# A change to a kernel

A Trainium2 kernel in Tile for eight cores. Each change is traced through the code before it is run; then its result is given, and at the end why.

## The inputs

From the reference program:

~~~python
D_MODEL = 1024
BATCH = 1
SEQ = 512
DEPTH = 1
DEC_BATCH = 1
DEC_SEQ = 256
PAST_LEN = 128
GRID_W = 64
EPS = 1e-6
POOL_WIDTH = D_MODEL // 2
POOL_WINDOWS = (2, 4, 8, 16)
POOL_GROUPS = len(POOL_WINDOWS)
POOL_GROUP_DIM = POOL_WIDTH // POOL_GROUPS
HEAD_DIM = 64
N_Q_HEADS = 8
N_KV_HEADS = 2
GQA_GROUP = N_Q_HEADS // N_KV_HEADS
ATTN_WIDTH = N_Q_HEADS * HEAD_DIM
KV_WIDTH = N_KV_HEADS * HEAD_DIM
MIX_WIDTH = POOL_WIDTH + ATTN_WIDTH
IN_WIDTH = POOL_WIDTH + ATTN_WIDTH + 2 * KV_WIDTH
ROPE_HALF = HEAD_DIM // 2
ROPE_THETA = 10000.0
ATTN_SCALE = 1.0 / math.sqrt(HEAD_DIM)
Q_BLOCK = 128
PEER_HEADS = 8
PEER_NKEYS = 128
PEER_EXPERTS = PEER_NKEYS * PEER_NKEYS
PEER_KEY_DIM = 256
PEER_HALF = PEER_KEY_DIM // 2
PEER_TOPK = 16
PEER_CHUNK = 128
kernel_name = "hymba_pool_gqa_peer_encoder"
_drawn_inputs = setup_float32
def setup_float32(seed: int = 0) -> dict:
    key = jax.random.key(0)
    ks = jax.random.split(key, 15)
    f32 = jnp.float32
    nrm = lambda k, shape, s: jax.random.normal(k, shape, f32) * s
    return {
        "x_prompt": nrm(ks[0], (BATCH, SEQ, D_MODEL), 1.0),
        "x_sample": nrm(ks[1], (DEC_BATCH, DEC_SEQ, D_MODEL), 1.0),
        "norm1_g": 1.0 + nrm(ks[2], (DEPTH, D_MODEL), 0.02),
        "w_in": nrm(ks[3], (DEPTH, D_MODEL, IN_WIDTH), D_MODEL ** -0.5),
        "pool_w": nrm(ks[4], (DEPTH, POOL_GROUPS, POOL_GROUP_DIM, POOL_GROUP_DIM), POOL_GROUP_DIM ** -0.5),
        "pool_scale": 1.0 + nrm(ks[5], (DEPTH, POOL_WIDTH), 0.02),
        "q_norm_g": 1.0 + nrm(ks[6], (DEPTH, HEAD_DIM), 0.02),
        "k_norm_g": 1.0 + nrm(ks[7], (DEPTH, HEAD_DIM), 0.02),
        "w_out": nrm(ks[8], (DEPTH, MIX_WIDTH, D_MODEL), MIX_WIDTH ** -0.5),
        "norm2_g": 1.0 + nrm(ks[9], (DEPTH, D_MODEL), 0.02),
        "peer_wq": nrm(ks[10], (DEPTH, D_MODEL, PEER_HEADS * PEER_KEY_DIM), D_MODEL ** -0.5),
        "peer_subkeys": nrm(ks[11], (DEPTH, PEER_HEADS, 2, PEER_NKEYS, PEER_HALF), PEER_HALF ** -0.5),
        "peer_u": nrm(ks[12], (DEPTH, PEER_EXPERTS, D_MODEL), D_MODEL ** -0.5),
        "peer_v": nrm(ks[13], (DEPTH, PEER_EXPERTS, D_MODEL), PEER_HEADS ** -0.5),
    }
def setup_float32(seed=0):
    import zlib
    import numpy as np
    out = dict(_drawn_inputs(seed))
    spreads = {}
    factors = {'norm1_g': 2.779, 'pool_scale': 8.216, 'q_norm_g': 8.0, 'k_norm_g': 8.0, 'norm2_g': 21.362}
    for name, (base, spread) in spreads.items():
        noise = np.random.default_rng([zlib.crc32(name.encode()), seed]).standard_normal(out[name].shape)
        drawn = base * np.exp(spread * noise) if base else spread * noise
        out[name] = __import__('jax').numpy.asarray(drawn.astype(out[name].dtype))
    for name, factor in factors.items():
        out[name] = (out[name] * factor).astype(out[name].dtype)
    return out
def setup_inputs():
    return {k: jnp.asarray(v).astype(jnp.bfloat16) for k, v in setup_float32(0).items()}
~~~

## The kernel

This version passes the check below. Parts that the changes do not touch are left out, as marked.

~~~python
import numpy as np
from concourse import mybir, bass
F32 = mybir.dt.float32
F16 = mybir.dt.float16
BF16 = mybir.dt.bfloat16
I32 = mybir.dt.int32
ALU = mybir.AluOpType
ACTF = mybir.ActivationFunctionType
AX = mybir.AxisListType
GROUPS = [list(range(8))]
NC = 8
PP, SS = 64, 32
T = PP + SS
EPS = 1e-6
WINDOWS = (2, 4, 8, 16)
STAIR = ((0, 1, 16), (1, 2, 8), (2, 4, 5), (4, 8, 3), (8, 16, 1))
NCAND = sum((a1 - a0) * n for a0, a1, n in STAIR)
def input_shard_spec():
    chip = ("core_a", "core_b", "hbm")
    return {
        "peer_wq": (None, None, chip),
        "peer_subkeys": (None, chip, None, None, None),
        "peer_u": (None, chip, None),
        "peer_v": (None, chip, None),
    }
def rope_tables():
    inv = 1.0 / (10000.0 ** (np.arange(0, 32, 2, dtype=np.float32) / 32))
    tab = np.zeros((NC, T, 128), np.float32)
    for c in range(NC):
        pos = np.concatenate([PP * c + np.arange(PP), SS * c + np.arange(SS)])
        row, col = (pos // 64).astype(np.float32), (pos % 64).astype(np.float32)
        ar, ac = row[:, None] * inv, col[:, None] * inv
        cos = np.concatenate([np.cos(ar), np.cos(ar), np.cos(ac), np.cos(ac)], 1)
        sin = np.concatenate([-np.sin(ar), np.sin(ar), -np.sin(ac), np.sin(ac)], 1)
        tab[c] = np.concatenate([cos, sin], 1)
    return tab
def band_tables():
    tab = np.zeros((NC, 128, 4, T), np.float32)
    for c in range(NC):
        for n, own, base_row, halo_row, col0 in ((512, PP, 0, T, 0), (256, SS, PP, T + 16, PP)):
            start = own * c
            where = {start + i: base_row + i for i in range(own)}
            for i in range(8):
                if start - 8 + i >= 0:
                    where[start - 8 + i] = halo_row + i
                if start + own + i < n:
                    where[start + own + i] = halo_row + 8 + i
            for g, w in enumerate(WINDOWS):
                for i in range(own):
                    t = start + i
                    lo, hi = max(t - w // 2, 0), min(t + w - w // 2, n)
                    for s in range(lo, hi):
                        tab[c, where[s], g, col0 + i] += 1.0 / (hi - lo)
                    tab[c, base_row + i, g, col0 + i] -= 1.0
    return tab.astype(np.float16)
def const_table():
    tab = np.zeros((NC, 128, 192 + 128), np.float32)
    tab[:, :, 0:192] = band_tables().reshape(NC, 128, 4 * T).view(np.float32)
    tab[:, 0:T, 192:320] = rope_tables()
    return tab
def bc(ap, shape, axis):
    return ap.unsqueeze(axis).to_broadcast(shape)
def kernel(tc, ins, outs):
    nc = tc.nc
    v, s, g, pe, sp = nc.vector, nc.scalar, nc.gpsimd, nc.tensor, nc.sync
    const_d = nc.inline_tensor(const_table(), name="const_tab")
    id16_d = nc.inline_tensor(np.eye(128, dtype=np.float16), name="id16_tab")
    xp, xs_in = ins["x_prompt"], ins["x_sample"]
    w_in, w_out, wq = ins["w_in"], ins["w_out"], ins["peer_wq"]
    pool_w, sk, u, vv = ins["pool_w"], ins["peer_subkeys"], ins["peer_u"], ins["peer_v"]
    from contextlib import ExitStack
    with ExitStack() as es:
        cp = es.enter_context(tc.sbuf_pool(name="const", bufs=1))
        big = es.enter_context(tc.sbuf_pool(name="big", bufs=1))
        pa = es.enter_context(tc.psum_pool(name="psA", bufs=2))
        pb = es.enter_context(tc.psum_pool(name="psB", bufs=4))
        kvP_all = big.tile([128, 2, NC, PP], F16, name="kvP_all")
        kvS_all = big.tile([128, 2, NC, SS], F16, name="kvS_all")
        xnP_all = big.tile([128, NC, 8, PP], F16, name="xnP_all")
        xnS_all = big.tile([128, NC, 8, SS], F16, name="xnS_all")
        sel = big.tile([128, 3, T], F16, name="sel")
        G_all = [big.tile([128, NC, 256], F16, name=f"G_all{j}") for j in range(6)]
        rcv = [big.tile([128, NC, 128], F16, name=f"rcv{j}") for j in range(6)]
# ... lines 84 to 89 left out
        sems = iter(cc.sems)
        def send(dst_ap, src_ap, **pat):
            sem = next(sems)
            n = cc.remote_dma_broadcast_einops(dst_ap, src_ap, remote_sem=sem, **pat)
            return lambda: cc.wait_inc(sem, n, acquire=[dst_ap])
        id16t = cp.tile([128, 128], F16, name="id16t")
        s.dma_start(out=id16t[:], in_=id16_d[:])
        id16 = id16t[:]
        grow = cp.tile([20, 128], BF16, name="grow")
        for i, (nm, n) in enumerate((("norm1_g", 8), ("norm2_g", 8), ("pool_scale", 4))):
            s.dma_start(out=grow[8 * i:8 * i + n, :], in_=ins[nm][0, :].rearrange("(k p) -> k p", p=128))
        s.preload_act_table_set("natural_log_exp_and_others")
        x = cp.tile([128, 1024], BF16, name="x")
        pid = sp.partition_id()
        sp.dma_start(out=x[0:PP, :], in_=xp[0, bass.ds(pid * PP, PP), :])
        sp.dma_start(out=x[PP:T, :], in_=xs_in[0, bass.ds(pid * SS, SS), :])
        wA = big.tile([128, 8, 1280], BF16, name="wA", tag="wA")
        wi_r = w_in[0].rearrange("(k p) n -> p k n", p=128)
        sp.dma_start(out=wA[:, :, 1024:1280], in_=wi_r[:, :, 1024:1280])
        for i in range(4):
            sp.dma_start(out=wA[:, 2 * i:2 * i + 2, 512:1024], in_=wi_r[:, 2 * i:2 * i + 2, 512:1024])
        qkg = cp.tile([T, 2, 64], BF16, name="qkg")
        g.dma_start(out=qkg[:, 1, :], in_=ins["k_norm_g"][0, :].partition_broadcast(T))
        g.dma_start(out=qkg[:, 0, :], in_=ins["q_norm_g"][0, :].partition_broadcast(T))
        pid = g.partition_id()
        ctab = cp.tile([128, 320], F32, name="ctab")
        g.dma_start(out=ctab[:], in_=const_d[bass.ds(pid, 1), :, :].rearrange("o p f -> (o p) f"))
        band = ctab[:, 0:192].bitcast(F16).rearrange("p (w f) -> p w f", w=4)
        rope = ctab[0:T, 192:320]
        left, right = (pid + 7) % 8, (pid + 1) % 8
        xh = cp.tile([32, 1024], BF16, name="xh")
        g.dma_start(out=xh[0:8, :], in_=xp[0, bass.ds(left * PP + PP - 8, 8), :])
        g.dma_start(out=xh[8:16, :], in_=xp[0, bass.ds(right * PP, 8), :])
        g.dma_start(out=xh[16:24, :], in_=xs_in[0, bass.ds(left * SS + SS - 8, 8), :])
        g.dma_start(out=xh[24:32, :], in_=xs_in[0, bass.ds(right * SS, 8), :])
        pw = cp.tile([128, 4, 128], BF16, name="pw")
        g.dma_start(out=pw[:], in_=pool_w[0].rearrange("g i o -> i g o"))
        u_r = u[0].rearrange("(a p) d -> p a d", p=128)
        uR = []
# ... lines 129 to 131 left out
        uR += [rcv[j][:].rearrange("p r f -> p (r f)").bitcast(BF16) for j in range(4)]
        def load_u(eng, i):
            if i < 6:
                f = G_all[i][:].rearrange("p r f -> p (r f)").bitcast(BF16).rearrange("p (a d) -> p a d", a=2)
                eng.dma_start(out=f, in_=u_r[:, 2 * i:2 * i + 2, :])
            else:
                for a in (2 * i, 2 * i + 1):
                    eng.dma_start(out=uR[a], in_=u_r[:, a, :])
        load_u(sp, 0)
        wB = big.tile([128, 8, 1024], BF16, name="wB", tag="wB")
        wo_r = w_out[0].rearrange("(k p) n -> p k n", p=128)
        wqt = big.tile([128, 8, 256], BF16, name="wqt")
        skR = big.tile([128, 2, 128], BF16, name="skR")
        eps = cp.tile([128, 1], F32, name="eps")
        v.memset(eps[:], EPS)
        ln64 = cp.tile([128, 1], F32, name="ln64")
        v.memset(ln64[:], -4.1588830833596715)
        ones = cp.tile([128, 128], BF16, name="ones")
        v.memset(ones[:], 1.0)
        idb = cp.tile([128, 128], BF16, name="idb")
        idf = cp.tile([128, 128], F32, name="idf")
        iota8 = cp.tile([128, 128, 8], F16, name="iota8")
        iotai = cp.tile([128, 4, 128], I32, name="iotai")
        uT = [big.tile([128, 8, 128], BF16, name=f"uT{a}") for a in range(16)]
        skT = big.tile([128, 2, 128], BF16, name="skT")
        half = [0]
        def fill(eng, n=1):
            for _ in range(n):
                a, h = divmod(half[0], 2)
                if a == 16:
                    return
                pt = pb.tile([128, 4, 128], BF16, name="ptu", tag="b")
                for k in range(4):
                    pe.transpose(pt[:, k, :], uR[a][:, (4 * h + k) * 128:(4 * h + k + 1) * 128], idb[:])
                (s.copy if eng is s else v.tensor_copy)(uT[a][:, 4 * h:4 * h + 4], pt[:])
                half[0] += 1
        x1s = cp.tile([128, T, 8], F32, name="x1s")
        xnTP = cp.tile([128, 8, PP], F16, name="xnTP")
        xnTS = cp.tile([128, 8, SS], F16, name="xnTS")
        kvT = [cp.tile([128, 2, n], F16, name=f"kvT{n}") for n in (PP, SS)]
        with tc.sbuf_pool(name="mixer", bufs=1) as mp:
            pg = pb.tile([128, 20], BF16, name="pg", tag="b")
            v.tensor_copy(idb[:], id16)
            pe.transpose(pg[:], grow[:], idb[0:20, 0:20])
            gT = cp.tile([128, 20], F32, name="gT")
            v.tensor_copy(gT[:], pg[:])
            g1, g2, psc = gT[:, 0:8], gT[:, 8:16], gT[:, 16:20]
            hT = []
            for i in (0, 1):
                xT = pb.tile([128, 4, T], F32, name="xT", tag="b")
                for k in range(4):
                    pe.matmul(xT[:, k, :], x[0:T, (4 * i + k) * 128:(4 * i + k + 1) * 128], id16[0:T, 0:T], start=True, stop=True)
                h = mp.tile([128, 4, T], F16, name=f"hT{i}")
                v.tensor_tensor(h[:], xT[:], bc(g1[:, 4 * i:4 * i + 4], [128, 4, T], 2), ALU.mult)
                hT.append(h)
            junk = mp.tile([128, 1024], BF16, name="junk")
            ss1 = mp.tile([T, 1], F32, name="ss1")
            s.activation(junk[0:T, :], x[0:T, :], ACTF.Square, accum_out=ss1[:])
            L1 = mp.tile([T, 1], F32, name="L1")
            s.activation(L1[:], ss1[:], ACTF.Ln, scale=1.0 / 1024, bias=eps[0:T, :])
            rsq = mp.tile([T, 1], F32, name="rsq")
            s.activation(rsq[:], L1[:], ACTF.Exp, scale=-1.0, bias=ln64[0:T, :])
            rs1 = mp.tile([T, 1], F32, name="rs1")
            s.activation(rs1[:], L1[:], ACTF.Exp, scale=-0.5)
            lrs = mp.tile([T, 1], F32, name="lrs")
            v.tensor_scalar(lrs[:], L1[:], -0.5, None, ALU.mult)
            tabs = [mp.tile([T, 2, 64], F32, name=f"tabs{i}") for i in (0, 1)]
            def make_tabs(i, sc):
                v.scalar_tensor_tensor(tabs[i][:, 0, :], rope[:, 0:64], sc, qkg[:, i, :], ALU.mult, ALU.mult)
                for b in (0, 1):
                    f = lambda ap, bb: ap.rearrange("p (c b f) -> p c b f", c=2, b=2)[:, :, bb, :]
                    v.scalar_tensor_tensor(f(tabs[i][:, 1, :], b), f(rope[:, 64:128], b), sc, f(qkg[:, i, :], 1 - b),
                                           ALU.mult, ALU.mult)
            make_tabs(1, 1.0)
            make_tabs(0, 0.125)
            zK = pb.tile([T, 256], F32, name="zK", tag="b")
            for k in range(8):
                pe.matmul(zK[:], hT[k // 4][:, k % 4, :], wA[:, k, 1024:1280], start=k == 0, stop=k == 7)
            def rope_parts(z, nh, ti, nm):
                t1 = mp.tile([T, nh, 64], F32, name="t1" + nm)
                t2 = mp.tile([T, nh, 64], F32, name="t2" + nm)
                for b in (0, 1):
                    f = lambda ap, bb: ap.rearrange("p (h c b f) -> p h c b f", c=2, b=2, f=16)[:, :, :, bb, :]
                    sn = f(tabs[ti][:, 1, :], b).to_broadcast([T, nh, 2, 16])
                    v.tensor_tensor(f(t2[:].rearrange("p h d -> p (h d)"), b), f(z, 1 - b), sn, ALU.mult)
                v.tensor_tensor(t1[:], z.rearrange("p (h d) -> p h d", d=64),
                                bc(tabs[ti][:, 0, :], [T, nh, 64], 1), ALU.mult)
                v.tensor_tensor(t1[:], t1[:], t2[:], ALU.add)
                return t1
            def head_scale(ss, nh, nm):
                rr = mp.tile([T, nh], F32, name="rr" + nm)
                s.activation(rr[:], ss, ACTF.Ln, scale=rsq[:], bias=eps[0:T, :])
                s.activation(rr[:], rr[:], ACTF.Exp, scale=-0.5, bias=lrs[:])
                return rr
            kv16 = mp.tile([T, 2, 128], F16, name="kv16")
            ssk = mp.tile([T, 2], F32, name="ssk")
# ... lines 228 to 231 left out
            tk = rope_parts(zK[:, 0:128], 2, 1, "k")
            v.tensor_tensor(kv16[:, 0, :].rearrange("p (h d) -> p h d", h=2), tk[:], bc(rrk[:], [T, 2, 64], 2), ALU.mult)
            zQ = pb.tile([T, 512], F32, name="zQ", tag="b")
            ptk = pb.tile([128, 2, T], F16, name="ptk", tag="b")
            for k in range(8):
                if k == 4:
                    for i in (0, 1):
                        pe.transpose(ptk[:, i, :], kv16[:, i, :], id16[0:T, 0:T])
                pe.matmul(zQ[:], hT[k // 4][:, k % 4, :], wA[:, k, 512:1024], start=k == 0, stop=k == 7)
            v.tensor_copy(kvT[0][:], ptk[:, :, 0:PP])
            s.copy(kvT[1][:], ptk[:, :, PP:T])
            wait_kv = [send(dst[:], kt[:], repeat="R p c t -> S p c R t") for dst, kt in zip((kvP_all, kvS_all), kvT)]
            g.dma_start(out=wA[:, :, 0:512], in_=wi_r[:, :, 0:512])
            for i in range(2):
                g.dma_start(out=wB[:, 4 * i:4 * i + 4, :], in_=wo_r[:, 4 * i:4 * i + 4, :])
            g.dma_start(out=wqt[:], in_=wq[0].rearrange("(k p) n -> p k n", p=128))
            load_u(g, 1)
            load_u(g, 2)
            g.iota(iotai[:], pattern=[[0, 4], [1, 128]], base=0, channel_multiplier=0)
            sqq = mp.tile([T, 8, 64], F32, name="sqq")
            s.activation(sqq[:], zQ[:].rearrange("p (h d) -> p h d", d=64), ACTF.Square)
            tq = rope_parts(zQ[:], 8, 0, "q")
            ssq = mp.tile([T, 8], F32, name="ssq")
            v.tensor_reduce(ssq[:], sqq[:], AX.X, ALU.add)
            rrq = head_scale(ssq[:], 8, "q")
            xhT = pb.tile([128, 8, 32], F32, name="xhT", tag="b")
            for k in range(8):
                pe.matmul(xhT[:, k, :], xh[:, k * 128:(k + 1) * 128], id16[0:32, 0:32], start=True, stop=True)
            ssh = mp.tile([128, 1], F32, name="ssh")
            s.activation(junk[T:128, :], xh[:], ACTF.Square, accum_out=ssh[T:128, :])
            rsh = mp.tile([128, 1], F32, name="rsh")
            s.activation(rsh[T:128, :], ssh[T:128, :], ACTF.Ln, scale=1.0 / 1024, bias=eps[T:128, :])
            s.activation(rsh[T:128, :], rsh[T:128, :], ACTF.Exp, scale=-0.5)
            q16 = mp.tile([T, 4, 2, 64], F16, name="q16")
            v.tensor_tensor(q16[:].rearrange("p j k d -> p k j d"), tq[:].rearrange("p (k j) d -> p k j d", k=2),
                            bc(rrq[:].rearrange("p (k j) -> p k j", k=2), [T, 2, 4, 64], 3), ALU.mult)
            fill(s, 2)
            ptq = pb.tile([128, 4, T], F16, name="ptq", tag="b")
            for j in range(4):
                pe.transpose(ptq[:, j, :], q16[:, j].rearrange("p k d -> p (k d)"), id16[0:T, 0:T])
            qTp = mp.tile([128, 4, PP], F16, name="qTp")
            qTs = mp.tile([128, 4, SS], F16, name="qTs")
            v.tensor_copy(qTp[:], ptq[:, :, 0:PP])
            s.copy(qTs[:], ptq[:, :, PP:T])
            hH = mp.tile([128, 8, 32], F16, name="hH")
            v.tensor_tensor(hH[:], xhT[:], bc(g1, [128, 8, 32], 2), ALU.mult)
            for w in wait_kv:
                w()
            S = []
            for kv in (0, 1):
                r = slice(kv * 64, kv * 64 + 64)
                for j in (0, 1):
                    ps = pa.tile([128, 512], F32, name="sp2", tag=f"a{j}")
                    pe.matmul(ps[:], qTp[r, 2 * j:2 * j + 2, :].rearrange("p h t -> p (h t)"),
                              kvP_all[r, 0].rearrange("p r t -> p (r t)"), start=True, stop=True)
                    S.append(ps[:])
            ptv = pb.tile([128, 6, 128], F16, name="ptv", tag="b")
# ... lines 289 to 292 left out
            for kv in (0, 1):
                r = slice(kv * 64, kv * 64 + 64)
                ps = pa.tile([128, 256], F32, name="sp3", tag=f"a{kv}")
# ... lines 296 to 298 left out
            V2 = mp.tile([128, 6, 2, 2, 64], F16, name="V2")
            ptv_r = ptv[:].rearrange("p b (k d) -> p b k d", k=2)
            nblk = [4, 4, 4, 4, 2, 2]
            p = [mp.tile([128, 128 * n], F16, name=f"p{i}") for i, n in enumerate(nblk)]
            PT = [mp.tile([128, n, 128], F16, name=f"PT{i}") for i, n in enumerate(nblk)]
            nm = [mp.tile([128, 1], F32, name=f"nm{i}") for i in range(6)]
            l = [mp.tile([128, 1], F32, name=f"l{i}") for i in range(6)]
            dg = [mp.tile([128, 128], F16, name=f"dg{i}") for i in range(6)]
            def smax(i):
                v.tensor_reduce(nm[i][:], S[i], AX.X, ALU.max, negate=True)
                s.activation(p[i][:], S[i], ACTF.Exp, bias=nm[i][:], accum_out=l[i][:])
            def diag(i):
                v.reciprocal(l[i][:], l[i][:])
                v.tensor_scalar(dg[i][:], id16, l[i][:], None, ALU.mult)
            def transp(i, eng):
                ps = pb.tile([128, nblk[i], 128], F32, name="ptp", tag="b")
                for b in range(nblk[i]):
                    pe.matmul(ps[:, b, :], p[i][:, b * 128:(b + 1) * 128], dg[i][:], start=True, stop=True)
                (s.copy if eng is s else v.tensor_copy)(PT[i][:], ps[:])
            smax(0)
            smax(1)
            diag(0)
            transp(0, s)
            smax(2)
            diag(1)
            transp(1, v)
            v.tensor_copy(V2[:, :, :, 1, :], ptv_r)
            s.copy(V2[:, :, :, 0, :], ptv_r)
            smax(3)
            diag(2)
            transp(2, s)
            zP = pb.tile([128, 512], F32, name="zP", tag="b")
            for k in range(8):
                pe.matmul(zP[0:T, :], hT[k // 4][:, k % 4, :], wA[:, k, 0:512], start=k == 0, stop=k == 7)
            for k in range(8):
                pe.matmul(zP[T:128, :], hH[:, k, :], wA[:, k, 0:512], start=k == 0, stop=k == 7)
            smax(4)
            diag(3)
            transp(3, v)
            zp16 = mp.tile([128, 512], F16, name="zp16")
            s.activation(zp16[0:T, :], zP[0:T, :], ACTF.Copy, scale=rs1[:])
            v.tensor_scalar(zp16[T:128, :], zP[T:128, :], rsh[T:128, :], None, ALU.mult)
            smax(5)
            diag(4)
            transp(4, s)
            dps = pb.tile([128, 4, T], F32, name="dps", tag="b")
            for w in range(4):
                pe.matmul(dps[:, w, :], zp16[:, w * 128:(w + 1) * 128], band[:, w, :], start=True, stop=True)
            diag(5)
            transp(5, v)
            dT = mp.tile([128, 4, T], F16, name="dT")
            s.copy(dT[:], dps[:])
            ops = pa.tile([128, 4, 2, 64], F32, name="ops", tag="a0")
            for i in range(4):
# ... lines 353 to 355 left out
            yps = pb.tile([128, 4, T], F32, name="yps", tag="b")
            for w in range(4):
                pe.matmul(yps[:, w, :], pw[:, w, :], dT[:, w, :], start=True, stop=True)
            ops2 = pa.tile([128, 2, 2, 2, 32], F32, name="ops2", tag="a1")
# ... lines 360 to 363 left out
            mixP = mp.tile([128, 4, T], F16, name="mixP")
            v.tensor_tensor(mixP[:], yps[:], bc(psc, [128, 4, T], 2), ALU.mult)
            mixA = mp.tile([128, 4, T], F16, name="mixA")
            for h in (0, 1):
                r = slice(h * 64, h * 64 + 64)
                (s.copy if h else v.tensor_copy)(mixA[r, :, 0:PP], ops[r, :, h, :])
# ... lines 370 to 373 left out
            x1T = [pa.tile([128, 4, 128], F32, name=f"x1T{i}", tag=f"a{i}") for i in (0, 1)]
            for db in range(8):
                pe.matmul(x1T[db // 4][:, db % 4, 0:T], x[0:T, db * 128:(db + 1) * 128], id16[0:T, 0:T], start=db % 4 == 0, stop=False)
            for db in range(8):
                for k in range(4):
                    pe.matmul(x1T[db // 4][:, db % 4, 0:T], wB[:, k, db * 128:(db + 1) * 128], mixP[:, k, :], start=False, stop=False)
            sqx = [mp.tile([128, 4, T], BF16, name=f"sqx{i}") for i in (0, 1)]
            xg = [mp.tile([128, 4, T], F32, name=f"xg{i}") for i in (0, 1)]
            ss2 = pb.tile([128, T], F32, name="ss2", tag="b")
# ... lines 383 to 391 left out
            rs2 = mp.tile([128, T], F32, name="rs2")
# ... lines 393 to 403 left out
        g.dma_start(out=skR[:], in_=sk[0, 0].rearrange("p k e -> k p e"))
        for i in range(3, 8):
            load_u(g, i)
        v_r = vv[0].rearrange("(a p) d -> p a d", p=128)
        vA = big.tile([128, 10, 1024], BF16, name="vA", tag="wA")
        for i in range(2):
            g.dma_start(out=vA[:, 5 * i:5 * i + 5, :], in_=v_r[:, 5 * i:5 * i + 5, :])
        vB = big.tile([128, 6, 1024], BF16, name="vB", tag="wB")
        g.dma_start(out=vB[:], in_=v_r[:, 10:16, :])
        g.iota(iota8[:], pattern=[[1, 128], [0, 8]], base=0, channel_multiplier=0, allow_small_or_imprecise_dtypes=True)
        def vblk(a):
            return vA[:, a, :] if a < 10 else vB[:, a - 10, :]
        while half[0] < 12:
            fill(s if half[0] % 2 else v)
        pts = pb.tile([128, 2, 128], BF16, name="skp", tag="b")
# ... lines 419 to 423 left out
        hidg = rp.tile([128, 16, 768], F16, name="hidg")
        wait_S()
        qT2 = rp.tile([128, 2, 768], F16, name="qT2")
        for hf in (0, 1):
            ps = pb.tile([128, 256], F32, name="qps", tag="b")
# ... lines 429 to 432 left out
        for hf in (0, 1):
            ps = pb.tile([128, 512], F32, name="qps", tag="b")
# ... lines 435 to 437 left out
        sE = rp.tile([128, 6, 2, 128], I32, name="sE")
        sv = rp.tile([128, 6, 2, 16], F32, name="sv")
        for i in range(3):
            ps = pb.tile([128, 2, 2, 128], F32, name="sps", tag="b")
# ... lines 442 to 449 left out
            tmp = [rp.tile([128, 128], F32, name="tmp", tag="tmp", bufs=4) for _ in rows]
# ... lines 451 to 456 left out
        def route():
            svi = sv[:].bitcast(I32)
            c1 = rp.tile([128, 6, 16], I32, name="c1")
            c2 = rp.tile([128, 6, 16], I32, name="c2")
            v.tensor_scalar(c1[:], svi[:, :, 0, :], 127, 7, ALU.bitwise_and, ALU.logical_shift_left)
            v.tensor_scalar(c2[:], svi[:, :, 1, :], 127, None, ALU.bitwise_and)
            mx = rp.tile([128, 6, 1], F32, name="mx")
            v.tensor_scalar(mx[:], sv[:, :, 0, 0:1], 1.0 / 64, None, ALU.add)
            d1 = rp.tile([128, 6, 16], F32, name="d1")
            d2 = rp.tile([128, 6, 16], F32, name="d2")
            v.tensor_tensor(d1[:], sv[:, :, 0, :], mx[:].to_broadcast([128, 6, 16]), ALU.subtract)
            v.tensor_tensor(d2[:], sv[:, :, 1, :], sv[:, :, 1, 0:1].to_broadcast([128, 6, 16]), ALU.subtract)
            cand = rp.tile([128, 6, NCAND], F32, name="cand")
            code = rp.tile([128, 6, NCAND], I32, name="code")
# ... lines 471 to 482 left out
            cv = rp.tile([128, 6, 16], F32, name="cv")
            rest = rp.tile([128, 6, NCAND], F32, name="rest")
# ... lines 485 to 491 left out
            cw = rp.tile([128, 6, 16], F32, name="cw")
            v.tensor_scalar(cw[:].bitcast(I32), cvi, -16384, 8192, ALU.bitwise_and, ALU.bitwise_or)
            s.activation(cw[:], cw[:], ACTF.Exp)
            ii = rp.tile([128, 2, 6, 16], I32, name="ii")
            v.tensor_scalar(ii[:, 0], cvi, 7, 127, ALU.logical_shift_right, ALU.bitwise_and)
            v.tensor_scalar(ii[:, 1], cvi, 127, None, ALU.bitwise_and)
            sel_t = rp.tile([128, 6, 3, 16], F16, name="sel_t")
            v.tensor_copy(sel_t[:, :, 0:2, :].rearrange("p h i k -> p i h k"), ii[:])
            zs = rp.tile([128, 6, 1], F32, name="zs")
# ... lines 501 to 503 left out
            pts = pb.tile([48, 6, 128], F16, name="pts", tag="b")
            for i in range(6):
                pe.transpose(pts[:, i, :], sel_t[:, i].rearrange("p i k -> p (i k)"), id16)
            selT = rp.tile([48, NC, T], F16, name="selT")
# ... lines 508 to 511 left out
        x1g = cp.tile([128, 6, 128], F32, name="x1g")
        waits = [None] * 6
        def gate_batches():
            for j in range(6):
                gs = big.tile([128, 128, 16], F16, name="gs", tag="uraw", bufs=3)
                for hf in (0, 1):
                    t0 = 16 * j + 8 * hf
                    oo = (rp, big)[hf].tile([128, 2, 128, 8], F16, name="oo", tag=("sE", "wqt")[hf])
# ... lines 520 to 524 left out
                    for q in (0, 1):
                        ps = pb.tile([128, 4, 128], F32, name="gps", tag="b")
# ... lines 527 to 534 left out
        for a in range(16):
            ps = pa.tile([128, 512], F32, name="hps", tag="a0")
# ... lines 537 to 544 left out
            ps = pa.tile([128, 256], F32, name="hps", tag="a1")
# ... lines 546 to 556 left out
            if a == 6:
                for jj in (0, 1):
                    ps = pb.tile([128, 3, 128], F32, name="xgp", tag="b")
# ... lines 560 to 562 left out
        def product(j):
            waits[j]()
            at = big.tile([128, 16, NC, 16], F16, name="at", tag="uraw", bufs=3)
            o = 16 * j if j < 4 else 16 * (j - 4)
            hv = hidg[:, :, 0:512] if j < 4 else hidg[:, :, 512:768]
            hv = hv.rearrange("p a (r t) -> p a r t", r=NC)[:, :, :, o:o + 16]
            gv = G_all[j][:].rearrange("p r (a t) -> p a r t", a=16)
            v.tensor_tensor(at[:], hv, gv, ALU.mult)
            return at
        def finish(j):
            rwaits[j]()
            sm = gp.tile([128, 128], F32, name="sm", tag="sm")
            v.tensor_reduce(sm[:], rcv[j][:].rearrange("p r c -> p c r"), AX.X, ALU.add)
            fin = gp.tile([128, 128], BF16, name="fin", tag="fin")
            v.tensor_tensor(fin[:], sm[:], x1g[:, j, :], ALU.add)
            return send(fin_all[j], fin[:], repeat="R p c -> S p R c")
        def store(j, w):
            w()
            o = outs[0][0] if j < 4 else outs[1][0]
            m = 16 * j if j < 4 else 16 * (j - 4)
            o = o.rearrange("(r m) (b c) -> m b r c", r=NC, b=8)[m:m + 16]
            sp.dma_start(out=o.rearrange("m b r c -> (m b) r c"), in_=fin_all[j])
        rwaits = [None] * 6
        at = product(0)
        pend = None
        for j in range(6):
            stage = big.tile([128, 1024], F16, name="stage", tag=f"uT{j}")
            nxt = product(j + 1) if j < 3 else None
            for h in (0, 1):
                ps = pa.tile([128, 512], F32, name="opsum", tag=f"a{h}")
# ... lines 593 to 598 left out
            if 3 <= j < 5:
                nxt = product(j + 1)
# ... lines 601 to 609 left out
~~~

## The check

Each version is built for the chip and then run in the instruction-level simulator with its race detector on. The run must end, and the outputs must be finite and agree with the reference within bounds. A version can fail by a data race, a semaphore race, a deadlock, NaN or inf, wrong values, a read of memory that it has not written, or a refusal by the build. The simulator fills memory that was never written with NaN and refuses most reads of bytes that still belong to an earlier tile. Tile gives a tile its slot at its first write; tiles of one tag take their slots in the order in which the code first writes them, while other ready work may be reordered; a deadlock over slots is found when the kernel is built.

## Change 1, to the kernel above

~~~diff
--- before.py
+++ after.py
@@ -53,17 +53,13 @@
                         tab[c, where[s], g, col0 + i] += 1.0 / (hi - lo)
                     tab[c, base_row + i, g, col0 + i] -= 1.0
     return tab.astype(np.float16)
-def const_table():
-    tab = np.zeros((NC, 128, 192 + 128), np.float32)
-    tab[:, :, 0:192] = band_tables().reshape(NC, 128, 4 * T).view(np.float32)
-    tab[:, 0:T, 192:320] = rope_tables()
-    return tab
 def bc(ap, shape, axis):
     return ap.unsqueeze(axis).to_broadcast(shape)
 def kernel(tc, ins, outs):
     nc = tc.nc
     v, s, g, pe, sp = nc.vector, nc.scalar, nc.gpsimd, nc.tensor, nc.sync
-    const_d = nc.inline_tensor(const_table(), name="const_tab")
+    rope_d = nc.inline_tensor(rope_tables(), name="rope_tab")
+    band_d = nc.inline_tensor(band_tables(), name="band_tab")
     id16_d = nc.inline_tensor(np.eye(128, dtype=np.float16), name="id16_tab")
     xp, xs_in = ins["x_prompt"], ins["x_sample"]
     w_in, w_out, wq = ins["w_in"], ins["w_out"], ins["peer_wq"]
@@ -95,10 +91,11 @@
         id16t = cp.tile([128, 128], F16, name="id16t")
         s.dma_start(out=id16t[:], in_=id16_d[:])
         id16 = id16t[:]
-        grow = cp.tile([20, 128], BF16, name="grow")
-        for i, (nm, n) in enumerate((("norm1_g", 8), ("norm2_g", 8), ("pool_scale", 4))):
-            s.dma_start(out=grow[8 * i:8 * i + n, :], in_=ins[nm][0, :].rearrange("(k p) -> k p", p=128))
+        pid = s.partition_id()
+        rope = cp.tile([T, 128], F32, name="rope")
+        s.dma_start(out=rope[:], in_=rope_d[bass.ds(pid, 1), :, :].rearrange("o p f -> (o p) f"))
         s.preload_act_table_set("natural_log_exp_and_others")
+        grow = [cp.tile([8, 128], BF16, name=f"grow{i}") for i in range(3)]
         x = cp.tile([128, 1024], BF16, name="x")
         pid = sp.partition_id()
         sp.dma_start(out=x[0:PP, :], in_=xp[0, bass.ds(pid * PP, PP), :])
@@ -108,20 +105,25 @@
         sp.dma_start(out=wA[:, :, 1024:1280], in_=wi_r[:, :, 1024:1280])
         for i in range(4):
             sp.dma_start(out=wA[:, 2 * i:2 * i + 2, 512:1024], in_=wi_r[:, 2 * i:2 * i + 2, 512:1024])
+        for i in range(2):
+            sp.dma_start(out=wA[:, 4 * i:4 * i + 4, 0:512], in_=wi_r[:, 4 * i:4 * i + 4, 0:512])
         qkg = cp.tile([T, 2, 64], BF16, name="qkg")
+        def load_g(i, nm, n):
+            g.dma_start(out=grow[i][0:n, :], in_=ins[nm][0, :].rearrange("(k p) -> k p", p=128))
+        load_g(0, "norm1_g", 8)
         g.dma_start(out=qkg[:, 1, :], in_=ins["k_norm_g"][0, :].partition_broadcast(T))
         g.dma_start(out=qkg[:, 0, :], in_=ins["q_norm_g"][0, :].partition_broadcast(T))
         pid = g.partition_id()
-        ctab = cp.tile([128, 320], F32, name="ctab")
-        g.dma_start(out=ctab[:], in_=const_d[bass.ds(pid, 1), :, :].rearrange("o p f -> (o p) f"))
-        band = ctab[:, 0:192].bitcast(F16).rearrange("p (w f) -> p w f", w=4)
-        rope = ctab[0:T, 192:320]
         left, right = (pid + 7) % 8, (pid + 1) % 8
         xh = cp.tile([32, 1024], BF16, name="xh")
         g.dma_start(out=xh[0:8, :], in_=xp[0, bass.ds(left * PP + PP - 8, 8), :])
         g.dma_start(out=xh[8:16, :], in_=xp[0, bass.ds(right * PP, 8), :])
         g.dma_start(out=xh[16:24, :], in_=xs_in[0, bass.ds(left * SS + SS - 8, 8), :])
         g.dma_start(out=xh[24:32, :], in_=xs_in[0, bass.ds(right * SS, 8), :])
+        band = cp.tile([128, 4, T], F16, name="band")
+        g.dma_start(out=band[:], in_=band_d[bass.ds(pid, 1), :, :, :].rearrange("o p w f -> (o p) w f"))
+        load_g(2, "pool_scale", 4)
+        load_g(1, "norm2_g", 8)
         pw = cp.tile([128, 4, 128], BF16, name="pw")
         g.dma_start(out=pw[:], in_=pool_w[0].rearrange("g i o -> i g o"))
         u_r = u[0].rearrange("(a p) d -> p a d", p=128)
@@ -137,7 +139,6 @@
             else:
                 for a in (2 * i, 2 * i + 1):
                     eng.dma_start(out=uR[a], in_=u_r[:, a, :])
-        load_u(sp, 0)
         wB = big.tile([128, 8, 1024], BF16, name="wB", tag="wB")
         wo_r = w_out[0].rearrange("(k p) n -> p k n", p=128)
         wqt = big.tile([128, 8, 256], BF16, name="wqt")
@@ -170,19 +171,21 @@
         xnTS = cp.tile([128, 8, SS], F16, name="xnTS")
         kvT = [cp.tile([128, 2, n], F16, name=f"kvT{n}") for n in (PP, SS)]
         with tc.sbuf_pool(name="mixer", bufs=1) as mp:
-            pg = pb.tile([128, 20], BF16, name="pg", tag="b")
             v.tensor_copy(idb[:], id16)
-            pe.transpose(pg[:], grow[:], idb[0:20, 0:20])
-            gT = cp.tile([128, 20], F32, name="gT")
-            v.tensor_copy(gT[:], pg[:])
-            g1, g2, psc = gT[:, 0:8], gT[:, 8:16], gT[:, 16:20]
+            def gain(i, n):
+                pg = pb.tile([128, n], BF16, name="pg", tag="b")
+                pe.transpose(pg[:], grow[i][0:n, :], idb[0:n, 0:n])
+                gT = cp.tile([128, n], F32, name=f"gT{i}")
+                v.tensor_copy(gT[:], pg[:])
+                return gT[:]
+            g1 = gain(0, 8)
             hT = []
             for i in (0, 1):
                 xT = pb.tile([128, 4, T], F32, name="xT", tag="b")
                 for k in range(4):
                     pe.matmul(xT[:, k, :], x[0:T, (4 * i + k) * 128:(4 * i + k + 1) * 128], id16[0:T, 0:T], start=True, stop=True)
-                h = mp.tile([128, 4, T], F16, name=f"hT{i}")
-                v.tensor_tensor(h[:], xT[:], bc(g1[:, 4 * i:4 * i + 4], [128, 4, T], 2), ALU.mult)
+                h = mp.tile([128, 4, 128], F16, name=f"hT{i}")
+                v.tensor_tensor(h[:, :, 0:T], xT[:], bc(g1[:, 4 * i:4 * i + 4], [128, 4, T], 2), ALU.mult)
                 hT.append(h)
             junk = mp.tile([128, 1024], BF16, name="junk")
             ss1 = mp.tile([T, 1], F32, name="ss1")
@@ -206,14 +209,16 @@
             make_tabs(0, 0.125)
             zK = pb.tile([T, 256], F32, name="zK", tag="b")
             for k in range(8):
-                pe.matmul(zK[:], hT[k // 4][:, k % 4, :], wA[:, k, 1024:1280], start=k == 0, stop=k == 7)
-            def rope_parts(z, nh, ti, nm):
+                pe.matmul(zK[:], hT[k // 4][:, k % 4, 0:T], wA[:, k, 1024:1280], start=k == 0, stop=k == 7)
+            def rope_parts(z, nh, ti, nm, between=None):
                 t1 = mp.tile([T, nh, 64], F32, name="t1" + nm)
                 t2 = mp.tile([T, nh, 64], F32, name="t2" + nm)
                 for b in (0, 1):
                     f = lambda ap, bb: ap.rearrange("p (h c b f) -> p h c b f", c=2, b=2, f=16)[:, :, :, bb, :]
                     sn = f(tabs[ti][:, 1, :], b).to_broadcast([T, nh, 2, 16])
                     v.tensor_tensor(f(t2[:].rearrange("p h d -> p (h d)"), b), f(z, 1 - b), sn, ALU.mult)
+                if between:
+                    between()
                 v.tensor_tensor(t1[:], z.rearrange("p (h d) -> p h d", d=64),
                                 bc(tabs[ti][:, 0, :], [T, nh, 64], 1), ALU.mult)
                 v.tensor_tensor(t1[:], t1[:], t2[:], ALU.add)
@@ -231,60 +236,75 @@
             s.activation(kv16[:, 1, :], zK[:, 128:256], ACTF.Copy, scale=rs1[:])
             tk = rope_parts(zK[:, 0:128], 2, 1, "k")
             v.tensor_tensor(kv16[:, 0, :].rearrange("p (h d) -> p h d", h=2), tk[:], bc(rrk[:], [T, 2, 64], 2), ALU.mult)
-            zQ = pb.tile([T, 512], F32, name="zQ", tag="b")
+            zQ = [pb.tile([T, 256], F32, name=f"zQ{hh}", tag="b") for hh in (0, 1)]
             ptk = pb.tile([128, 2, T], F16, name="ptk", tag="b")
             for k in range(8):
-                if k == 4:
+                if k == 6:
                     for i in (0, 1):
                         pe.transpose(ptk[:, i, :], kv16[:, i, :], id16[0:T, 0:T])
-                pe.matmul(zQ[:], hT[k // 4][:, k % 4, :], wA[:, k, 512:1024], start=k == 0, stop=k == 7)
+                rhs = wA[:, k, 512:1024].rearrange("p (k hh n) -> p hh k n", k=2, hh=2)
+                for hh in (0, 1):
+                    pe.matmul(zQ[hh][:], hT[k // 4][:, k % 4, 0:T], rhs[:, hh], start=k == 0, stop=k == 7)
             v.tensor_copy(kvT[0][:], ptk[:, :, 0:PP])
             s.copy(kvT[1][:], ptk[:, :, PP:T])
+            v.memset(uR[0][0:1, 0:1], 0.0)
             wait_kv = [send(dst[:], kt[:], repeat="R p c t -> S p c R t") for dst, kt in zip((kvP_all, kvS_all), kvT)]
-            g.dma_start(out=wA[:, :, 0:512], in_=wi_r[:, :, 0:512])
+            load_u(sp, 0)
             for i in range(2):
-                g.dma_start(out=wB[:, 4 * i:4 * i + 4, :], in_=wo_r[:, 4 * i:4 * i + 4, :])
-            g.dma_start(out=wqt[:], in_=wq[0].rearrange("(k p) n -> p k n", p=128))
-            load_u(g, 1)
-            load_u(g, 2)
+                sp.dma_start(out=wB[:, 4 * i:4 * i + 4, :], in_=wo_r[:, 4 * i:4 * i + 4, :])
+            sp.dma_start(out=wqt[:], in_=wq[0].rearrange("(k p) n -> p k n", p=128))
+            sp.dma_start(out=skR[:], in_=sk[0, 0].rearrange("p k e -> k p e"))
+            for i in (1, 2, 3, 4):
+                load_u(sp, i)
             g.iota(iotai[:], pattern=[[0, 4], [1, 128]], base=0, channel_multiplier=0)
-            sqq = mp.tile([T, 8, 64], F32, name="sqq")
-            s.activation(sqq[:], zQ[:].rearrange("p (h d) -> p h d", d=64), ACTF.Square)
-            tq = rope_parts(zQ[:], 8, 0, "q")
-            ssq = mp.tile([T, 8], F32, name="ssq")
-            v.tensor_reduce(ssq[:], sqq[:], AX.X, ALU.add)
-            rrq = head_scale(ssq[:], 8, "q")
+            g.iota(iota8[:], pattern=[[1, 128], [0, 8]], base=0, channel_multiplier=0, allow_small_or_imprecise_dtypes=True)
             xhT = pb.tile([128, 8, 32], F32, name="xhT", tag="b")
             for k in range(8):
                 pe.matmul(xhT[:, k, :], xh[:, k * 128:(k + 1) * 128], id16[0:32, 0:32], start=True, stop=True)
+            g2, psc = gain(1, 8), gain(2, 4)
+            qTp = [mp.tile([128, 2, PP], F16, name=f"qTp{hh}") for hh in (0, 1)]
+            qTs = mp.tile([128, 4, SS], F16, name="qTs")
+            ssq = [mp.tile([T, 4], F32, name=f"ssq{hh}") for hh in (0, 1)]
+            q16 = [mp.tile([T, 2, 2, 64], F16, name=f"q16{hh}") for hh in (0, 1)]
+            sqq = [mp.tile([T, 4, 64], F32, name=f"sqq{hh}") for hh in (0, 1)]
+            for hh in (0, 1):
+                s.activation(sqq[hh][:], zQ[hh][:].rearrange("p (h d) -> p h d", d=64), ACTF.Square)
+            zP = pb.tile([128, 512], F32, name="zP", tag="b")
+            for hh in (0, 1):
+                tq = rope_parts(zQ[hh][:], 4, 0, f"q{hh}", lambda: v.tensor_reduce(ssq[hh][:], sqq[hh][:], AX.X, ALU.add))
+                rrq = head_scale(ssq[hh][:], 4, f"q{hh}")
+                v.tensor_tensor(q16[hh][:].rearrange("p j k d -> p k j d"), tq[:].rearrange("p (k j) d -> p k j d", k=2),
+                                bc(rrq[:].rearrange("p (k j) -> p k j", k=2), [T, 2, 2, 64], 3), ALU.mult)
+                if hh == 0:
+                    for i in (0, 1):
+                        v.tensor_tensor(hT[i][:, :, T:128], xhT[:, 4 * i:4 * i + 4], bc(g1[:, 4 * i:4 * i + 4], [128, 4, 32], 2), ALU.mult)
+                    for k in range(6):
+                        pe.matmul(zP[:], hT[k // 4][:, k % 4, :], wA[:, k, 0:512], start=k == 0, stop=False)
+            for hh in (0, 1):
+                ptq = pb.tile([128, 2, T], F16, name="ptq", tag="b")
+                for j in range(2):
+                    pe.transpose(ptq[:, j, :], q16[hh][:, j].rearrange("p k d -> p (k d)"), id16[0:T, 0:T])
+                (s.copy if hh else v.tensor_copy)(qTp[hh][:], ptq[:, :, 0:PP])
+                (s.copy if hh else v.tensor_copy)(qTs[:, 2 * hh:2 * hh + 2, :], ptq[:, :, PP:T])
+                if hh == 0:
+                    for k in (6, 7):
+                        pe.matmul(zP[:], hT[k // 4][:, k % 4, :], wA[:, k, 0:512], start=False, stop=k == 7)
             ssh = mp.tile([128, 1], F32, name="ssh")
             s.activation(junk[T:128, :], xh[:], ACTF.Square, accum_out=ssh[T:128, :])
-            rsh = mp.tile([128, 1], F32, name="rsh")
-            s.activation(rsh[T:128, :], ssh[T:128, :], ACTF.Ln, scale=1.0 / 1024, bias=eps[T:128, :])
-            s.activation(rsh[T:128, :], rsh[T:128, :], ACTF.Exp, scale=-0.5)
-            q16 = mp.tile([T, 4, 2, 64], F16, name="q16")
-            v.tensor_tensor(q16[:].rearrange("p j k d -> p k j d"), tq[:].rearrange("p (k j) d -> p k j d", k=2),
-                            bc(rrq[:].rearrange("p (k j) -> p k j", k=2), [T, 2, 4, 64], 3), ALU.mult)
-            fill(s, 2)
-            ptq = pb.tile([128, 4, T], F16, name="ptq", tag="b")
-            for j in range(4):
-                pe.transpose(ptq[:, j, :], q16[:, j].rearrange("p k d -> p (k d)"), id16[0:T, 0:T])
-            qTp = mp.tile([128, 4, PP], F16, name="qTp")
-            qTs = mp.tile([128, 4, SS], F16, name="qTs")
-            v.tensor_copy(qTp[:], ptq[:, :, 0:PP])
-            s.copy(qTs[:], ptq[:, :, PP:T])
-            hH = mp.tile([128, 8, 32], F16, name="hH")
-            v.tensor_tensor(hH[:], xhT[:], bc(g1, [128, 8, 32], 2), ALU.mult)
+            rs0 = mp.tile([128, 1], F32, name="rs0")
+            s.activation(rs0[T:128, :], ssh[T:128, :], ACTF.Ln, scale=1.0 / 1024, bias=eps[T:128, :])
+            s.activation(rs0[T:128, :], rs0[T:128, :], ACTF.Exp, scale=-0.5)
+            s.copy(rs0[0:T, :], rs1[:])
             for w in wait_kv:
                 w()
-            S = []
-            for kv in (0, 1):
-                r = slice(kv * 64, kv * 64 + 64)
-                for j in (0, 1):
-                    ps = pa.tile([128, 512], F32, name="sp2", tag=f"a{j}")
-                    pe.matmul(ps[:], qTp[r, 2 * j:2 * j + 2, :].rearrange("p h t -> p (h t)"),
+            S = [None] * 4
+            for j in (0, 1):
+                for kv in (0, 1):
+                    r = slice(kv * 64, kv * 64 + 64)
+                    ps = pa.tile([128, 512], F32, name="sp2", tag=f"a{kv}")
+                    pe.matmul(ps[:], qTp[j][r].rearrange("p h t -> p (h t)"),
                               kvP_all[r, 0].rearrange("p r t -> p (r t)"), start=True, stop=True)
-                    S.append(ps[:])
+                    S[2 * kv + j] = ps[:]
             ptv = pb.tile([128, 6, 128], F16, name="ptv", tag="b")
             for b in range(4):
                 pe.transpose(ptv[:, b, :], kvP_all[:, 1, 2 * b:2 * b + 2, :].rearrange("p r t -> p (r t)"), id16)
@@ -316,67 +336,62 @@
                     pe.matmul(ps[:, b, :], p[i][:, b * 128:(b + 1) * 128], dg[i][:], start=True, stop=True)
                 (s.copy if eng is s else v.tensor_copy)(PT[i][:], ps[:])
             smax(0)
+            smax(2)
+            zp16 = mp.tile([128, 512], F16, name="zp16")
+            s.activation(zp16[:], zP[:], ACTF.Copy, scale=rs0[:])
+            diag(0)
+            transp(0, v)
             smax(1)
-            diag(0)
-            transp(0, s)
-            smax(2)
-            diag(1)
-            transp(1, v)
-            v.tensor_copy(V2[:, :, :, 1, :], ptv_r)
-            s.copy(V2[:, :, :, 0, :], ptv_r)
-            smax(3)
             diag(2)
             transp(2, s)
-            zP = pb.tile([128, 512], F32, name="zP", tag="b")
-            for k in range(8):
-                pe.matmul(zP[0:T, :], hT[k // 4][:, k % 4, :], wA[:, k, 0:512], start=k == 0, stop=k == 7)
-            for k in range(8):
-                pe.matmul(zP[T:128, :], hH[:, k, :], wA[:, k, 0:512], start=k == 0, stop=k == 7)
-            smax(4)
-            diag(3)
-            transp(3, v)
-            zp16 = mp.tile([128, 512], F16, name="zp16")
-            s.activation(zp16[0:T, :], zP[0:T, :], ACTF.Copy, scale=rs1[:])
-            v.tensor_scalar(zp16[T:128, :], zP[T:128, :], rsh[T:128, :], None, ALU.mult)
-            smax(5)
-            diag(4)
-            transp(4, s)
             dps = pb.tile([128, 4, T], F32, name="dps", tag="b")
             for w in range(4):
                 pe.matmul(dps[:, w, :], zp16[:, w * 128:(w + 1) * 128], band[:, w, :], start=True, stop=True)
+            smax(3)
+            dT = mp.tile([128, 4, T], F16, name="dT")
+            s.copy(dT[:], dps[:])
+            diag(1)
+            transp(1, v)
+            yps = pb.tile([128, 4, T], F32, name="yps", tag="b")
+            for w in range(4):
+                pe.matmul(yps[:, w, :], pw[:, w, :], dT[:, w, :], start=True, stop=True)
+            s.copy(V2[:, :, :, 0, :], ptv_r)
+            smax(4)
+            diag(3)
+            transp(3, s)
+            mixP = mp.tile([128, 4, T], F16, name="mixP")
+            v.tensor_tensor(mixP[:], yps[:], bc(psc, [128, 4, T], 2), ALU.mult)
+            smax(5)
+            v.tensor_copy(V2[:, :, :, 1, :], ptv_r)
+            diag(4)
+            transp(4, s)
             diag(5)
             transp(5, v)
-            dT = mp.tile([128, 4, T], F16, name="dT")
-            s.copy(dT[:], dps[:])
             ops = pa.tile([128, 4, 2, 64], F32, name="ops", tag="a0")
-            for i in range(4):
+            ops2 = pa.tile([128, 2, 2, 2, 32], F32, name="ops2", tag="a1")
+            x1T = [pa.tile([128, 4, 128], F32, name=f"x1T{i}", tag=f"a{i}") for i in (0, 1)]
+            def early(db):
+                pe.matmul(x1T[db // 4][:, db % 4, 0:T], x[0:T, db * 128:(db + 1) * 128], id16[0:T, 0:T], start=db % 4 == 0, stop=False)
+                for k in range(4):
+                    pe.matmul(x1T[db // 4][:, db % 4, 0:T], wB[:, k, db * 128:(db + 1) * 128], mixP[:, k, :], start=False, stop=False)
+            for n, i in enumerate((0, 2, 1, 3)):
                 for b in range(4):
                     pe.matmul(ops[:, i].rearrange("p h t -> p (h t)"), V2[:, b, i // 2].rearrange("p r d -> p (r d)"),
                               PT[i][:, b, :], start=b == 0, stop=b == 3)
-            yps = pb.tile([128, 4, T], F32, name="yps", tag="b")
-            for w in range(4):
-                pe.matmul(yps[:, w, :], pw[:, w, :], dT[:, w, :], start=True, stop=True)
-            ops2 = pa.tile([128, 2, 2, 2, 32], F32, name="ops2", tag="a1")
+            mixA = mp.tile([128, 4, T], F16, name="mixA")
+            for h in (0, 1):
+                r = slice(h * 64, h * 64 + 64)
+                (s.copy if h else v.tensor_copy)(mixA[r, :, 0:PP], ops[r, :, h, :])
             for kv in (0, 1):
                 for b in range(2):
                     pe.matmul(ops2[:, kv].rearrange("p a h t -> p (a h t)"), V2[:, 4 + b, kv].rearrange("p r d -> p (r d)"),
                               PT[4 + kv][:, b, :], start=b == 0, stop=b == 1)
-            mixP = mp.tile([128, 4, T], F16, name="mixP")
-            v.tensor_tensor(mixP[:], yps[:], bc(psc, [128, 4, T], 2), ALU.mult)
-            mixA = mp.tile([128, 4, T], F16, name="mixA")
-            for h in (0, 1):
-                r = slice(h * 64, h * 64 + 64)
-                (s.copy if h else v.tensor_copy)(mixA[r, :, 0:PP], ops[r, :, h, :])
+            for db in range(8):
+                early(db)
             for h in (0, 1):
                 r = slice(h * 64, h * 64 + 64)
                 (s.copy if h else v.tensor_copy)(
                     mixA[r, :, PP:T].rearrange("p (k a) t -> p k a t", k=2), ops2[r, :, :, h, :])
-            x1T = [pa.tile([128, 4, 128], F32, name=f"x1T{i}", tag=f"a{i}") for i in (0, 1)]
-            for db in range(8):
-                pe.matmul(x1T[db // 4][:, db % 4, 0:T], x[0:T, db * 128:(db + 1) * 128], id16[0:T, 0:T], start=db % 4 == 0, stop=False)
-            for db in range(8):
-                for k in range(4):
-                    pe.matmul(x1T[db // 4][:, db % 4, 0:T], wB[:, k, db * 128:(db + 1) * 128], mixP[:, k, :], start=False, stop=False)
             sqx = [mp.tile([128, 4, T], BF16, name=f"sqx{i}") for i in (0, 1)]
             xg = [mp.tile([128, 4, T], F32, name=f"xg{i}") for i in (0, 1)]
             ss2 = pb.tile([128, T], F32, name="ss2", tag="b")
@@ -401,16 +416,15 @@
                     wait_P = send(xnP_all[:], xnTP[:], repeat="R p k t -> S p R k t")
             for i in (0, 1):
                 s.copy(x1s[:, :, 4 * i:4 * i + 4].rearrange("p t b -> p b t"), x1T[i][:, :, 0:T])
-        g.dma_start(out=skR[:], in_=sk[0, 0].rearrange("p k e -> k p e"))
-        for i in range(3, 8):
-            load_u(g, i)
+        v.memset(uR[10][0:1, 0:1], 0.0)
+        for i in range(5, 8):
+            load_u(sp, i)
         v_r = vv[0].rearrange("(a p) d -> p a d", p=128)
         vA = big.tile([128, 10, 1024], BF16, name="vA", tag="wA")
         for i in range(2):
-            g.dma_start(out=vA[:, 5 * i:5 * i + 5, :], in_=v_r[:, 5 * i:5 * i + 5, :])
+            sp.dma_start(out=vA[:, 5 * i:5 * i + 5, :], in_=v_r[:, 5 * i:5 * i + 5, :])
         vB = big.tile([128, 6, 1024], BF16, name="vB", tag="wB")
-        g.dma_start(out=vB[:], in_=v_r[:, 10:16, :])
-        g.iota(iota8[:], pattern=[[1, 128], [0, 8]], base=0, channel_multiplier=0, allow_small_or_imprecise_dtypes=True)
+        sp.dma_start(out=vB[:], in_=v_r[:, 10:16, :])
         def vblk(a):
             return vA[:, a, :] if a < 10 else vB[:, a - 10, :]
         while half[0] < 12:
@@ -587,7 +601,7 @@
         pend = None
         for j in range(6):
             stage = big.tile([128, 1024], F16, name="stage", tag=f"uT{j}")
-            nxt = product(j + 1) if j < 3 else None
+            nxt = product(j + 1) if j < 5 else None
             for h in (0, 1):
                 ps = pa.tile([128, 512], F32, name="opsum", tag=f"a{h}")
                 for a in range(16):
@@ -596,8 +610,6 @@
                     if j == 0 and a % 4 == 3:
                         next(gb)
                 (v.tensor_copy if h else s.copy)(stage[:, h * 512:(h + 1) * 512], ps[:])
-            if 3 <= j < 5:
-                nxt = product(j + 1)
             at = nxt
             rwaits[j] = send(rcv[j][:], stage[:], rearrange="R (S q) (b c) -> S (q b) R c", sizes={"b": 8})
             if j:
~~~

### Trace

1. The hunks in order:
 - `const_tab` splits into `rope_d` [8,96,128] F32 and `band_d` [8,128,4,96] F16.
 - `grow` becomes three [8,128] tiles. `rope` loads on `s`.
 - `wA[..., 0:512]` moves to `sp`. Gain and `band` loads go to `g`. `load_u(sp, 0)` moves.
 - `gain()` replaces the joint `pg`/`gT`. `hT` widens to [128,4,128].
 - `rope_parts` gains `between`.
 - `zQ` and the q tiles split by `hh`. `memset(uR[0])` is added, and the wB, wqt, skR and u loads move to `sp`. `zP` moves early, `rs0` replaces `rsh`, `hH` and `fill(s, 2)` go, and `S` is reindexed.
 - The softmax order changes, `ops`, `ops2` and `x1T` are reordered, and `early(db)` appears.
 - `memset(uR[10])` is added; late loads go to `sp`.
 - `product(j + 1)` is hoisted for j = 3, 4.

2. Constants. `rope_tables()` fills [8,96,128]; one row through `ds(pid, 1)` is [96,128], the shape of `rope`. `pid` there is `s.partition_id()` on queue `s`. `band` uses the `pid` set from `g`, on queue `g`, and (o p) w f is [128,4,96]. The dtypes match, so no DMA casts. Later uses, `rope[:, 0:64]` and `band[:, w, :]`, index tiles of the same shapes. Every name is defined before its use.

3. Gains. Does any transpose read unwritten rows? `load_g(2, "pool_scale", 4)` fills rows 0:4, and `gain(2, 4)` reads `grow[2][0:4, :]` with a 4x4 identity. Both others fill and read 8 rows. The bf16 outputs have 8 or 4 columns, so each pair fills one word, as the Trainium skill's PSUM page requires. `gT{i}` names keep the copies apart. `g2, psc` are set before `bc(psc, ...)`.

4. The widened `hT`. `h[:, :, 0:T]` is written first, and zK and zQ read only `0:T`. Columns 96:128 come from `xhT[:, 4*i:4*i+4]`, [128,4,32], for both i, in the `hh == 0` branch before the first zP matmul. So `hT[k // 4][:, k % 4, :]` is fully written. Rows 96..127 of zP then follow `xh` order: prompt left, prompt right, sample left, sample right. `band_tables` puts prompt halos at T and T+8, sample halos at T+16 and T+24. The rows agree.

5. The zQ columns. `"p (k hh n) -> p hh k n"` splits 512 as 2 x 2 x 128: column 256k + 128hh + n. For hh=1, k=1, n=64 that is 448, head 7. The old head was 4k + j with j = 2hh + n//64 = 3, again 7. In the half, `tq` viewed as (k j) has k=2, j=2, and `q16[hh]` is [T,j,k,64]. `qTp[hh]` equals old `qTp[:, 2hh:2hh+2]`, and `qTs[:, 2*hh:2*hh+2]` keeps the old layout.

6. Is the operand legal? `rhs[:, hh]` is [128,2,128] while `zQ[hh][:]` is [96,256]. Both cover 256 elements per partition, below the 512-column limit, and dim 0 is the partition step. The printed matmuls elsewhere flatten their operands, so a builder demanding equal rank could object. Nothing printed settles that; the Trainium skill does not say. This remains a residual risk, not a finding.

7. zP accumulation. k=0 has `start=True`, k=1..5 follow, then `ptq` transposes run, then k=6,7. Do the transposes clear zP's bits? The Trainium skill's PSUM page limits such clearing to the bank written. `ptq` is another live tile of tag "b", and two live tiles never share a bank. zP's sum survives, and k=7 stops it.

8. Slots of `pb` (4). First writes: pg, xT0, xT1, zK take A, B, C, D; zQ0, zQ1, ptk take A, B, C; xhT takes D once kv16 and the k statistics have consumed zK. pg for g2 and psc reuse C after the kvT copies; zP takes C. Its first matmul needs hT's halo columns, which are written from xhT, so D frees too. ptq0 takes A after rope on zQ0, ptq1 takes D, and ptv takes B. Could ptv starve the rest? It is held until both V2 copies, leaving three slots. ptp0, ptp2, dps, ptp1, yps, ptp3, ptp4, ptp5 each free by one copy or multiply that needs no later tile. dps needs `zp16`, which itself frees zP. No cycle appears.

9. Slots of `pa` (2 each). a0: S[0], S[1], sp3, ops, x1T0. a1: S[2], S[3], sp3, ops2, x1T1. sp3 for kv=0 waits on `smax(0)`; for kv=1 on `smax(2)`. Both come first on the softmax side and need only the first scores. ops needs S[1] gone, ops2 needs S[3] gone, and x1T needs `smax(4)` and `smax(5)`. All precede their matmuls' own inputs. `S = [None] * 4` is filled at 0, 2, 1, 3. The lines adding entries 4 and 5 are left out, but were append-compatible with a list of four.

10. ops and x1T flags. ops runs groups i = 0, 2, 1, 3 one after the other, each with b=0 starting; disjoint columns, and a finished group only loses bits. In `early`, db=0 starts x1T0; db=1..3 have `start=False` on clear bits, so the x term overwrites, then four wB products add. db=4 starts x1T1. The old all-x-first order gave the same sums. The closing mixA lines are left out and untouched.

11. rs0. Rows 96:128 get Ln then Exp from `ssh`; rows 0:96 get `s.copy(rs0[0:T, :], rs1[:])`. `zp16` reads all 128 after both. The old split scales are the same values.

12. u loads. `uR[0]` is used as the first view of G_all[0] and `uR[10]` as one of G_all[5] (the building lines are left out, but `load_u` writes blocks 2i and 2i+1 to G_all[i]). The memsets merely delay the loads: WAW edges make the DMA land last. Does dropping `fill(s, 2)` lose a transpose? `while half[0] < 12` now starts from 0 and still ends at 12, so uT[0..5] are filled. Blocks load in order i = 0..7.

13. Queue `sp`. wA, then u0, wB, wqt, skR, u1..u4, u5..u7, vA, vB. vA waits for all wA readers, up to zP's k=7, whose operands are loaded earlier. vB waits for all wB readers, the `early` reads among them; wB too is loaded earlier than vB. `store` comes last. Nothing that vA waits for sits behind it on `sp`.

14. `product(j + 1)` at j=3, 4. It calls `waits[4]` and `waits[5]`. Are they set? Old code called them in the same iterations, and the section jumped over runs `next(gb)` only for j == 0. gate_batches is partly left out, yet its state there is unchanged. Tag uraw has 3 buffers: at4 is written while at3 is live and can take a freed slot, likely at1's, whose matmuls ran at j=1. The G exchanges of all cores were traced before this iteration's `rcv` send, so no cross-core cycle follows.

15. Space. `grow` adds about 512 bytes to const; rope plus band is 512 + 768 = 1280, equal to ctab. The mixer adds hT's 2 x 256 and drops hH's 512. Growth is small and the total cannot be formed.

16. Weighing. No race, cycle or unwritten read was found. The riskiest new access is zP's read of hT columns 96:128, closed by `v.tensor_tensor(hT[i][:, :, T:128], ...)` for both i ahead of it. The open point is the rank difference in the zQ matmul, a possible build refusal. The forecast is a pass.

Verdict before the run: it passes the check (chance of passing: 77 in 100).

### Result

The version passed the check.

## Why change 1 passed

A near version deadlocked:

~~~text
concourse.bass_interp.DeadlockException: Deadlock detected!
Tile sp3_391 (needed by I-392, InstMatmult from kernel.py::315) is waiting for a slot of tag 'a0' of pool 'psA' (bufs=2); all of that tag's slots are held by sp2_376, sp2_380.
If the tiles on a line above must be live at the same time, raise bufs= for their tag or give some of them another tag.
Core 0, ins I-394, InstMatmult from kernel.py::315 deadlocked waiting for instruction I-392, InstMatmult from kernel.py::315 to start in instruction I-394
Core 0, ins I-427, InstMatmult from kernel.py::177 deadlocked waiting for instruction I-394, InstMatmult from kernel.py::315 to start in instruction I-427
[cut]
~~~

From that version to this one:

~~~diff
--- before.py
+++ after.py
@@ -262,4 +262,5 @@
             for k in range(8):
                 pe.matmul(xhT[:, k, :], xh[:, k * 128:(k + 1) * 128], id16[0:32, 0:32], start=True, stop=True)
+            g2, psc = gain(1, 8), gain(2, 4)
             qTp = [mp.tile([128, 2, PP], F16, name=f"qTp{hh}") for hh in (0, 1)]
             qTs = mp.tile([128, 4, SS], F16, name="qTs")
@@ -335,5 +336,4 @@
                     pe.matmul(ps[:, b, :], p[i][:, b * 128:(b + 1) * 128], dg[i][:], start=True, stop=True)
                 (s.copy if eng is s else v.tensor_copy)(PT[i][:], ps[:])
-            g2, psc = gain(1, 8), gain(2, 4)
             smax(0)
             smax(2)
~~~

The easiest place to break is `sp3` of tag `a0`. The tag has two buffers, and `S[0]` and `S[1]` hold both, so the first `sp3` matmul must wait until `smax(0)` has read `S[0]`. That is safe only if nothing ahead of `smax(0)` on the Vector engine needs a TensorE instruction queued behind `sp3`.

The line that keeps it so is `g2, psc = gain(1, 8), gain(2, 4)` right after the `xhT` matmuls. Its `pe.transpose(pg[:], ...)` and `v.tensor_copy(gT[:], pg[:])` then precede the scores on both engines.

The near version called it just before `smax(0)`. The `gT` copy sat ahead of the `tensor_reduce` of `smax(0)` and needed a transpose written after `sp3`. The message fits: `sp3_391` finds `a0` held by `sp2_376` and `sp2_380`, I-394 waits for I-392, and I-427 waits for I-394; its line 177, counted from the hunk headers, is `pe.transpose(pg[:], ...)` in `gain`. The message is cut; the closing edge, copy before `smax(0)`, comes from the code order, which `tc.manual_schedule()` in the left-out lines keeps on each engine.

`smax(2)` second likewise frees `a1` for the second `sp3` before `transp(0, v)` needs TensorE.

The trace in hindsight. The forecast was right. Step 9 decided it: it named `smax(0)` and `smax(2)` as what frees the two `sp3` slots, and that they come first. It did not ask what stands ahead of `smax(0)` on the Vector engine, and step 3 checked the gains for bytes and names but not for their place in the queues. That is the risk the near version met, so the closing was incomplete.

One sentence of step 9 is false: "All precede their matmuls' own inputs" does not hold for `x1T`. Its first matmul in `early` needs only `x` and `id16t`, which are loaded at the start, and `mixP` is written before `smax(5)`. The wait is harmless, because `smax(4)` and `smax(5)` need only TensorE work written ahead of `x1T`.

Step 9 on entries 4 and 5 of `S`, step 12 on the `uR` views and on `half[0]` starting from 0, and step 14 on the exchanges and on `at1`'s slot of `uraw`, a tag that the `gs` tiles share, rested on left-out lines. The result settles the rank doubt of step 6 for the builder and the slot questions of steps 8, 9 and 14 for the build; nothing about a chip.

To carry over. When a helper that pairs a TensorE instruction with a Vector copy is moved, check that it does not land between a matmul waiting for a PSUM slot and the Vector read that frees that slot.
